# A change to a kernel

A Trainium2 kernel in Tile. Each change is traced through the code before it is run; then its result is given, and at the end why.

## The inputs

From the reference program:

~~~python
D_MODEL = 1024
BATCH = 1
SEQ = 512
DEPTH = 1
GRID_W = 64
PLE_DIM = 256
ATT_HEADS = 8
ATT_KV_HEADS = 2
HEAD_DIM = 128
Q_BLOCK = 128
ROPE_THETA = 10000.0
DN_HEADS = 8
DN_DK = 128
DN_DV = 128
CONV_K = 5
CHUNK = 64
EPS = 1e-6
ATT_W = ATT_HEADS * HEAD_DIM
KV_W = ATT_KV_HEADS * HEAD_DIM
DN_KW = DN_HEADS * DN_DK
DN_VW = DN_HEADS * DN_DV
IN_SIZES = (ATT_W, KV_W, KV_W, ATT_W,
            DN_KW, DN_KW, DN_VW, 2 * DN_HEADS, 2 * DN_HEADS, DN_VW,
            D_MODEL, D_MODEL)
IN_W = ATT_W + 2 * KV_W + ATT_W + 2 * DN_KW + DN_VW + 4 * DN_HEADS + DN_VW + 2 * D_MODEL
kernel_name = 'hybrid_gqa_axialrope_gated_deltanet_bidir_block'
_drawn_inputs = setup_inputs
def setup_inputs(seed: int = 0) -> dict:
    key = jax.random.key(seed)
    ks = jax.random.split(key, 20)
    nrm = lambda k, shape, scale: jax.random.normal(k, shape, jnp.float32) * scale
    gain = lambda k, shape: 1.0 + 0.02 * jax.random.normal(k, shape, jnp.float32)
    dt = jnp.exp(jax.random.uniform(ks[8], (DEPTH, 2, DN_HEADS), jnp.float32,
                                    math.log(1e-3), math.log(1e-1)))
    return {
        'x': nrm(ks[0], (BATCH, SEQ, D_MODEL), 1.0),
        'p': nrm(ks[1], (DEPTH, BATCH, SEQ, PLE_DIM), 1.0),
        'norm_pre': gain(ks[2], (DEPTH, D_MODEL)),
        'w_in': nrm(ks[3], (DEPTH, D_MODEL, IN_W), D_MODEL ** -0.5),
        'q_norm': gain(ks[4], (DEPTH, HEAD_DIM)),
        'k_norm': gain(ks[5], (DEPTH, HEAD_DIM)),
        'conv_w': nrm(ks[6], (DEPTH, CONV_K, 2 * DN_KW + DN_VW), CONV_K ** -0.5),
        'a_log': jnp.log(jax.random.uniform(ks[7], (DEPTH, 2, DN_HEADS), jnp.float32, 1.0, 16.0)),
        'dt_bias': dt + jnp.log(-jnp.expm1(-dt)),
        'dn_norm': gain(ks[9], (DEPTH, DN_DV)),
        'w_br_att': nrm(ks[10], (DEPTH, ATT_W, D_MODEL), ATT_W ** -0.5),
        'w_br_dn': nrm(ks[11], (DEPTH, DN_VW, D_MODEL), DN_VW ** -0.5),
        'w_out': nrm(ks[12], (DEPTH, D_MODEL, D_MODEL), D_MODEL ** -0.5),
        'norm_post': gain(ks[13], (DEPTH, D_MODEL)),
        'w_ple_proj': nrm(ks[14], (DEPTH, PLE_DIM, D_MODEL), PLE_DIM ** -0.5),
        'w_ple_gate': nrm(ks[15], (DEPTH, D_MODEL, D_MODEL), D_MODEL ** -0.5),
        'ple_norm': gain(ks[16], (DEPTH, D_MODEL)),
    }
def setup_inputs(seed=0):
    import zlib
    import numpy as np
    out = dict(_drawn_inputs(seed))
    spreads = {}
    factors = {'norm_pre': 2.885,
     'q_norm': 8.0,
     'k_norm': 8.0,
     'dn_norm': 14.5,
     'norm_post': 13.663,
     'ple_norm': 19.24}
    for name, (base, spread) in spreads.items():
        noise = np.random.default_rng([zlib.crc32(name.encode()), seed]).standard_normal(out[name].shape)
        drawn = base * np.exp(spread * noise) if base else spread * noise
        out[name] = __import__('jax').numpy.asarray(drawn.astype(out[name].dtype))
    for name, factor in factors.items():
        out[name] = (out[name] * factor).astype(out[name].dtype)
    return out
~~~

## The kernel

This version passes the check below. Parts that the changes do not touch are left out, as marked.

~~~python
import heapq
import numpy as np
import concourse.bass as bass
from concourse import mybir
from concourse.masks import make_identity
from concourse._compat import with_exitstack
F32 = mybir.dt.float32
F32R = mybir.dt.float32r
AF = mybir.ActivationFunctionType
ALU = mybir.AluOpType
AX = mybir.AxisListType
SYNC = mybir.DependencyInfo(mybir.DependencyClass.Sync, mybir.DependencyReason.DATA)
S = 512
NT = 4
D = 1024
EPS = 1e-6
SLABS = [(k, n) for k in ("dk", "dq", "dv", "dz", "az", "gA", "gB", "ydn", "yatt") for n in range(8)]
# ... lines 18 to 20 left out
class Event:
    def __init__(self):
        self.t = None
    def set(self, t):
        self.t = t
class Flow:
    def __init__(self, slots):
        self.now = 0.0
# ... lines 29 to 34 left out
    def spawn(self, gen, prio):
        ev = Event()
        self.n += 1
        self.parts.append([prio, self.n, gen, ("at", 0.0), ev])
        return ev
# ... lines 40 to 47 left out
    def slot(self, engs, dur, dep):
        t = max(self.now + 0.2, dep + 0.15)
        while True:
            at = [self.fit(e, dur, t) for e in engs]
            if all(a == t for a, _ in at):
                return t, [i for _, i in at]
            t = max(a for a, _ in at)
    def op(self, eng, dur, dep, fn, *a, **k):
        engs = eng if isinstance(eng, tuple) else (eng,)
        t, at = self.slot(engs, dur, dep)
# ... lines 58 to 77 left out
    def free(self, tag, t=None):
        self.slots[tag].append(self.now if t is None else t)
# ... lines 80 to 87 left out
    def flush(self):
        while self.later and self.later[0][0] <= self.now + 1e-9:
            _, _, fn, a, k = heapq.heappop(self.later)
            fn(*a, **k)
    def run(self):
        while self.parts:
# ... lines 94 to 114 left out
            except StopIteration as e:
                self.parts.remove(best)
                best[4].set(max(self.now, e.value or 0.0))
# ... lines 118 to 122 left out
        self.now = 1e9
# ... lines 124 to 133 left out
PR = dict(dec=8, dm1=8, y=7, conv=9, gate=0, kv=9, q=4, head=6, ple=1, prep=2, tab=1)
# ... lines 135 to 140 left out
LAND = "c2"
# ... lines 142 to 147 left out
def layer(ctx, tc, x, xT, pw0, wp1, wt, wba, wn, rows, qkn, hd16, npost, pnorm, dnorm, cs, out):
    nc = tc.nc
    pe, act, dve, pool, sync = nc.tensor, nc.scalar, nc.vector, nc.gpsimd, nc.sync
    caps = {"wraw": 2, "whi": 2, "wlo": 2, "f2": 5, "c2": 4, "blk": 3, "gi": 2, "go": 2, "mm": 5, "aux": 3}
    F = Flow({**caps, **{f"u{i}": 1 for i in range(17)}})
    op, free, spawn = F.op, F.free, F.spawn
    def link(later, ahead):
        tc.add_manual_dep(later.ins, ahead.ins.name, SYNC, reason="not beside each other")
    F.link = link
    def A(dur, dep, fn, *a, **k):
        return op("ACT", dur, dep, fn, *a, **k)
    def V(dur, dep, fn, *a, **k):
        return op("DVE", dur, dep, fn, *a, **k)
    def W(dur, dep, fn, *a, **k):
        return op(("DVE", "POOL"), dur, dep, fn, *a, **k)
# ... lines 163 to 171 left out
    def tile(tag, shape, dt=F32):
        cnt[0] += 1
        return sb.tile(list(shape), dt, tag=tag, bufs=caps.get(tag, 1), name=f"{tag}_{cnt[0]}")
# ... lines 175 to 178 left out
    def bank(tag, shape=(128, 512)):
        cnt[0] += 1
        return ps.tile(list(shape), F32, tag=tag, bufs=caps[tag], name=f"{tag}_{cnt[0]}")
# ... lines 182 to 187 left out
    def split(src, hi, lo, dep, n, sbuf=False, slow=False, soon=False):
        t = A(0.08 + n * 0.00085, dep, act.copy, hi, src)
        eng = "DVE"
        if sbuf:
            eng = ("DVE", "POOL")
            tv = F.slot(eng, n * 0.00113, t)[0] + n * 0.00113
            tp = F.slot(("POOL",), n * 0.00232, t)[0] + n * 0.00232
            if slow or tp < tv + (0.0 if soon else HOT if chains[0] else COOL):
                eng = "POOL"
        fn = (pool if eng == "POOL" else dve).tensor_sub
        t2 = op(eng, n * (0.00232 if eng == "POOL" else 0.00113), t, fn, lo, src, hi.bitcast(F32))
        return t, t2
# ... lines 200 to 205 left out
    ident = const([128, 128], "ident")
    make_identity(nc, ident)
# ... lines 208 to 215 left out
    pool.tensor_add(four, ident[:, 0:32], ident[:, 32:64])
    for i in (2, 3):
        pool.tensor_add(four, four, ident[:, 32 * i:32 * i + 32])
    two = four[0:64, :]
# ... lines 220 to 235 left out
    def rsqrt(n, dep, s, mul, eps, post=1.0, src=None):
        def fn():
            pool.tensor_scalar(out=s, in0=s if src is None else src, scalar1=mul, scalar2=eps, op0=ALU.mult, op1=ALU.add)
            power(s, s, -0.5)
            if post != 1.0:
                pool.tensor_scalar(out=s, in0=s, scalar1=post, scalar2=None, op0=ALU.mult)
        return G(0.65 + 0.17 * n + (0.2 if post != 1.0 else 0.0), dep, fn)
    cw = const([128, 128], "cw")
    dnn = const([128, 1], "dnn")
# ... lines 245 to 247 left out
    h_ev = [Event() for _ in range(8)]
# ... lines 249 to 259 left out
    def first_loads():
# ... lines 261 to 267 left out
        for t in range(NT):
# ... lines 269 to 271 left out
            if t == 1:
                tw = Q(4, 0.0, raw, wp1)
                for j in range(2):
                    ple["w", 1, j] = raw[:, j, :], tw
        wb = tile("f2", [128, 8, 32])
        load["wb"] = wb, Q(1, 0.0, wb, wba)
        first.set(F.now)
# ... lines 279 to 281 left out
        yield from fetch(names[:1])
# ... lines 283 to 285 left out
        load["dnn"] = Q(0.1, 0.0, dnn, dnorm.rearrange("(p o) -> p o", o=1))
        third.set(F.now)
    first, second_ev, third = Event(), Event(), Event()
    def first_splits():
# ... lines 290 to 296 left out
        def parts(src, dst, t):
            th = A(0.55, t, act.copy, dst[:, 0], src)
            return th, W(0.64, th, dve.tensor_sub, dst[:, 1], src, dst[:, 0].bitcast(F32))
# ... lines 300 to 319 left out
        load["tws"] = W(0.35, th, dve.tensor_sub, ws[:, :, 32:64], wb, ws[:, :, 0:32].bitcast(F32))
# ... lines 321 to 325 left out
        second_ev.set(F.now)
    def h_part():
# ... lines 328 to 334 left out
        rb = bank("aux", [128, 4, 128])
        for t in range(NT):
            yield "at", ts[t] + 0.15
            pe.matmul(rb[:, t, :], st[:, t:t + 1].to_broadcast([128, 128]), ident, start=True, stop=True)
# ... lines 339 to 342 left out
        def normed(k):
            xt, tx = load["xT", k // 2]
            xt = xt[:, k % 2, :]
            tk.append(V(0.75, max(tr, tx, load["cw"]), dve.scalar_tensor_tensor, out=xt, in0=xt,
                        scalar=cw[:, 120 + k:121 + k], in1=rb, op0=ALU.mult, op1=ALU.mult))
        normed(0)
        yield "at", max(F.now, load[names[0]][1] - 0.2)
        for k in range(8):
# ... lines 351 to 354 left out
            _, te = split(load["xT", k // 2][0][:, k % 2, :], hh(k), hl(k), tk[k], 512, True, slow=k % 2 == 1, soon=True)
            h_ev[k].set(te + 0.2)
# ... lines 357 to 360 left out
        G(0.1, load["dnn"], pool.tensor_scalar, out=dnn, in0=dnn, scalar1=0.5, scalar2=None, op0=ALU.mult)
# ... lines 362 to 365 left out
    def lend(u, kind, t0, t1):
# ... lines 367 to 369 left out
        tags = [f"{kind}{u}_{i}" for i in range(2 if kind == "raw" else 1)]
# ... lines 371 to 387 left out
    def fetch(names):
        for name in names:
# ... lines 390 to 400 left out
            fetched[name].set(F.now)
    def loader(names):
        for name in names:
# ... lines 404 to 424 left out
            _, tl = split(raw, hi, lo, t, 1024, True, soon=name is names[0])
            free(held["raw", name], tl)
            slab[name][0].set(tl + 0.2)
            slab[name][1] = (hi, lo)
    def gemm_t(name, mh=hh, ml=hl, need=None):
# ... lines 430 to 434 left out
        o = bank("mm")
# ... lines 436 to 445 left out
    def gemm_n(name, t, sh, sl_, ks=range(8), need=None, cols=slice(0, 512)):
        yield "get", "mm"
        n = cols.stop - cols.start
        o = bank("mm", [128, n])
# ... lines 450 to 461 left out
    def gemm_k(name, sh, sl_):
        o = []
        for t in range(NT):
            yield "get", "mm"
            o.append(bank("mm"))
# ... lines 467 to 479 left out
    GATES = {k: dram(f"gate_{k}", [8, 128, 512]) for k in ("az", "dz", "gA", "gB")}
    gate_ev = {}
    def gate_tail(kind, n, o):
# ... lines 483 to 485 left out
        if kind[0] != "g":
            ta = V(0.67, ta, dve.scalar_tensor_tensor, out=t, in0=t, scalar=1.0, in1=o, op0=ALU.add, op1=ALU.mult)
# ... lines 488 to 494 left out
    def gate_job(kind, n):
        o = yield from gemm_t((kind, n))
        gate_ev[kind, n] = spawn(gate_tail(kind, n, o), PR["gate"])
    def gate_in(kind, n, tag="gi"):
        while gate_ev[kind, n].t is None:
            yield "at", F.now + 1.0
        yield "ev", gate_ev[kind, n]
        yield "get", tag
        t = tile(tag, [128, 512])
        return t, Q(2, 0.0, t, GATES[kind][n])
# ... lines 505 to 510 left out
    def half_masks():
        M = tile("f2", [128, 4, 128])
# ... lines 513 to 522 left out
        for i, src in ((0, 1), (1, 0)):
            a = slice(src * 64, src * 64 + 64)
            t = G(0.25, t, pool.tensor_scalar, out=M[:, i + 2, a], in0=M[:, i, a], scalar1=-1.0, scalar2=0.0,
                  op0=ALU.mult, op1=ALU.add)
# ... lines 527 to 529 left out
    def decay():
# ... lines 531 to 536 left out
        pb = bank("mm")
# ... lines 538 to 547 left out
        baT = tile("f2", [128, 512])
# ... lines 549 to 552 left out
        pn = bank("mm", [128, 4, 32])
# ... lines 554 to 558 left out
        gv = bank("mm", [128, 5, 2, 4, 8])
# ... lines 560 to 578 left out
        tz = V(0.15, th, dve.tensor_scalar, out=zr, in0=z, scalar1=0.0, scalar2=None, op0=ALU.max)
        t = V(0.15, max(t, tz), dve.tensor_add, u, u, zr)
# ... lines 581 to 587 left out
        ph = bank("aux", [128, 4, 32])
# ... lines 589 to 593 left out
        ci = tile("f2", [128, 64])
# ... lines 595 to 601 left out
        pt = bank("aux", [128, 128])
        pe.transpose(pt[:64, :], ci, ident)
# ... lines 604 to 606 left out
        cr = tile("f2", [128, 128])
        ti = A(0.25, 0.0, act.copy, cr[:64, :], pt[:64, :])
# ... lines 609 to 612 left out
        dec_ev.set(F.now)
        yield "get", "aux"
        pc = bank("aux", [128, 6, 32])
# ... lines 616 to 620 left out
        te = V(0.15, te, dve.tensor_scalar, out=nec, in0=ex[:, 0], scalar1=-1.0, scalar2=None, op0=ALU.mult)
# ... lines 622 to 630 left out
    so = const([128, 2, 4, 4], "so")
    kT, qT, kn, nv = [None] * 2, [None] * 2, [None] * 2, [None] * 2
    def conv_silu2(po, row, y, dst):
        t = A(0.57, 0.0, act.activation, y, po, AF.Copy, scale=cw[:, row + 2 * 24:row + 2 * 24 + 1])
        for tap in (0, 1, 3, 4):
            s = tap - 2
            a, b = max(0, -s), 512 - max(0, s)
            t = V(0.75, t, dve.scalar_tensor_tensor, out=y[:, a:b], in0=po[:, a + s:b + s],
                  scalar=cw[:, row + tap * 24:row + tap * 24 + 1], in1=y[:, a:b], op0=ALU.mult, op1=ALU.add) - 0.1
        t2 = A(0.52, t + 0.1, act.activation, po, y, AF.Tanh, scale=0.5)
        t = V(0.68, t2, dve.scalar_tensor_tensor, out=dst, in0=po, scalar=1.0, in1=y, op0=ALU.add, op1=ALU.mult)
        free("mm", t)
        return t
    def transposed(src):
        yield "get", "mm"
        o = bank("mm", [128, 4, 128])
        for c in range(NT):
            pe.transpose(o[:, c, :], src[:, c * 128:(c + 1) * 128], ident)
        yield "pe", 0.436
        return o
    def sumsq(pt, dst, dep=0.0):
        yield "get", "f2"
        sq = tile("f2", [128, 4, 128])
        ta = A(0.5, dep, act.activation, sq, pt, AF.Square)
# ... lines 655 to 657 left out
    def small_blocks(src, dep):
        T = tile("f2", [128, 4, 4, 32])
        return T, V(0.64, dep, dve.transpose, T.rearrange("p a j q -> p j a q"), src)
    def turned(T, dep, name, dst):
        B = dram(name, [4, 32, 4, 128])
        tw = Q(2, dep, B.rearrange("P i a n -> (P i) a n"), T.rearrange("p a j q -> p a (j q)"))
        t = tw
        for a in range(4):
            t = Q(WIDE, tw, dst[32 * a:32 * a + 32].rearrange("p P j q -> p P (j q)"), B[:, :, a, :].rearrange("P i n -> i P n"))
        return tw, t
    def conv_tail(kind, hd, po, nke):
        g, h = hd // 4, hd % 4
        yield "get", "f2"
        y = tile("f2", [128, 512])
        if kind == "dv":
            yield "get", "f2"
            dst = tile("f2", [128, 512])
# ... lines 675 to 682 left out
        T, t = small_blocks(dst, t)
        if kind == "dv":
            free("f2", t)
            yield "get", LAND
            L = tile(LAND, [128, 4, 4, 32])
            tw, t = turned(T, t, f"B{kind}{hd}", L)
            free("f2", tw)
            yield "ev", nke
            yield "at", t - 0.5
            i_ = L.rearrange("p P j q -> p j P q")
            o_ = nv[g][:, :, h, :].rearrange("p j (P q) -> p j P q", P=4)
# ... lines 694 to 698 left out
            free(LAND, t)
            return t
        if kind == "dk":
            yield "get", LAND
            L = tile(LAND, [128, 4, 4, 32])
            tw, t2 = turned(T, t, f"B{kind}{hd}", L)
            spawn(land_k(hd, L, t2), PR["conv"])
            yield "at", t - 0.2
            yield "get", "f2"
            sq = tile("f2", [128, 4, 4, 32])
        else:
            sq = T
        ta = A(0.5, t, act.activation, sq, T, AF.Square)
        if kind == "dk":
            free("f2", max(ta, tw))
# ... lines 714 to 716 left out
    kn_ev = [Event() for _ in range(8)]
    def land_k(hd, L, t):
        yield "at", t - 0.5
        o = kn[hd // 4][:, :, hd % 4, :].rearrange("p j (P q) -> p j P q", P=4)
        t = either(t, ("ACT", 0.57, act.copy, o, L.rearrange("p P j q -> p j P q")), ("POOL", 0.7, pool.tensor_copy, o, L.rearrange("p P j q -> p j P q")))
        free(LAND, t)
        kn_ev[hd].set(t)
    def sums(kind, g):
        yield "at", F.now + 0.3
        yield "get", "mm"
        o = bank("mm", [128, 16])
# ... lines 728 to 731 left out
    def k_stats(g, evs, dec):
        for e in evs:
            yield "ev", e
        o = yield from sums("dk", g)
# ... lines 736 to 741 left out
        nj_ev[g].set(t)
# ... lines 743 to 745 left out
        return G(0.2, t, pool.tensor_scalar, out=nk[:, g], in0=nk[:, g], scalar1=0.5, scalar2=None, op0=ALU.mult)
    nj_ev = [Event(), Event()]
    def q_stats(g, evs):
        for e in evs:
            yield "ev", e
        o = yield from sums("dq", g)
# ... lines 752 to 757 left out
    def turn(key):
        begun[key] = begun.get(key, -1) + 1
        return begun[key]
    def conv_job(kind, hd):
        g = hd // 4
        nth = turn((kind, g))
# ... lines 764 to 774 left out
        o = yield from gemm_t((kind, hd))
        conv_ev[kind, hd] = spawn(conv_tail(kind, hd, o, stat_ev.get(("k", g))), PR["conv"])
        if nth == 3:
            evs = [conv_ev[kind, 4 * g + i] for i in range(4)]
            if kind != "dv":
                stat_ev[kind[1], g] = spawn(k_stats(g, evs, dec) if kind == "dk" else q_stats(g, evs), 4)
            conv_ready[kind, g].set(F.now)
# ... lines 782 to 788 left out
    def prep(g, d):
# ... lines 790 to 798 left out
        for c in range(NT):
# ... lines 800 to 816 left out
            else:
                t = A(0.57, W(0.68, t, exps2), act.activation, E, E, AF.Exp)
# ... lines 819 to 821 left out
        if away:
            t = max(tE[g, d, c] for c in range(NT))
            free("u16", t)
            spilled.set(F.now)
# ... lines 826 to 837 left out
        E_ev[g, d].set(F.now)
    spilled, sub_ev = Event(), Event()
    def phase_a(g):
# ... lines 841 to 852 left out
        for c in range(NT):
            cc = slice(c * 128, (c + 1) * 128)
            yield "get", "aux"
            kk = bank("aux", [128, 4, 128])
# ... lines 857 to 860 left out
            qk = bank("aux", [128, 4, 128])
# ... lines 862 to 882 left out
        for _ in range(3):
            yield "get", "blk"
        b, w, tt = (tile("blk", [128, 32, 32]) for _ in range(3))
        t = Q(4, max(tl + [t]), b, dB)
        yield "at", t - 0.5
        t = W(0.65, t, dve.tensor_scalar, out=w, in0=b, scalar1=-1.0, scalar2=None, op0=ALU.mult)
        t = W(0.15, t, dve.memset, w.rearrange("p a b -> p (a b)")[:, 0:1024:33], 1.0)
        def step(m):
            sh = [128, m, 31 - m]
            dve.tensor_tensor(out=tt[:, 0:m, 0:31 - m], in0=b[:, 0:m, m:m + 1].to_broadcast(sh),
                              in1=w[:, m:m + 1, m + 1:].to_broadcast(sh), op=ALU.mult)
            return dve.tensor_sub(w[:, 0:m, m + 1:], w[:, 0:m, m + 1:], tt[:, 0:m, 0:31 - m])
        chains[0] += 1
        if g == 0:
            sub_ev.set(F.now)
        for m in range(30, 0, -1):
            t = W(0.32 + 2 * m * (31 - m) * 0.00104, t - 0.1, step, m)
# ... lines 900 to 931 left out
        m1 = bank("aux", [128, 16, 32])
        for s in range(16):
            for d, P, Q_ in combos:
                pe.matmul(m1[r32(Q_), s, :], LT[d][r32(P), s, r32(Q_)], VT[d][r32(P), s, r32(P % 2)], start=True, stop=True)
# ... lines 936 to 944 left out
        v1 = bank("aux", [128, 16, 32])
        for s in range(16):
            for d, P, Q_ in combos:
                pe.matmul(v1[r32(P), s, :], M[r32(Q_), s, :], LT[d][r32(Q_), s, r32(Q_)], start=True, stop=True)
# ... lines 949 to 952 left out
        for d, P, Q_ in combos:
            t = V(0.62, 0.0, dve.tensor_scalar, out=LT[d][r32(P), :, r32(Q_)], in0=v1[r32(P)], scalar1=-1.0,
                  scalar2=None, op0=ALU.mult)
            t2 = V(0.6, t, dve.transpose, VT[d][r32(Q_), :, r32(P % 2)], LT[d][r32(P), :, r32(Q_)])
# ... lines 957 to 961 left out
        for i in range(2):
            yield "get", "aux"
            m2 = bank("aux", [128, 8, 64])
            for s in range(8):
                for d in range(2):
                    P, Q_ = r64[d], r64[1 - d]
                    pe.matmul(m2[Q_, s, :], LT[d][P, 8 * i + s, Q_], VT[d][P, 8 * i + s, :], start=True, stop=True)
# ... lines 969 to 976 left out
        for i in range(2):
            yield "get", "aux"
            v3 = bank("aux", [128, 8, 64])
            for s in range(8):
                for d in range(2):
                    P, Q_ = r64[d], r64[1 - d]
                    pe.matmul(v3[P, s, :], M2[Q_, 8 * i + s, :], LT[d][Q_, 8 * i + s, Q_], start=True, stop=True)
# ... lines 984 to 986 left out
            t = V(0.62, 0.0, dve.tensor_scalar, out=LT[0][r64[0], 8 * i:8 * i + 8, r64[1]], in0=v3[r64[0]], scalar1=-1.0,
                  scalar2=None, op0=ALU.mult)
# ... lines 989 to 992 left out
    oo = [None, None]
# ... lines 994 to 996 left out
    def phase_b(g, d, ae, st8):
# ... lines 998 to 1003 left out
        o = oo[g]
        tS = 0.0
        for s in range(NT):
            c = s if d == 0 else NT - 1 - s
            cc = slice(c * 128, (c + 1) * 128)
            if s > 0:
                yield "at", tS + 0.3
                yield "get", "aux"
                kS = bank("aux", [128, 4, 128])
# ... lines 1013 to 1017 left out
                t = heads(1.05, 0.0, lambda h, r=r, kS=kS, c=c: dve.scalar_tensor_tensor(
                    out=r[:, h, :], in0=kS[:, h, :], scalar=nec[:, d, c, 4 * g + h:4 * g + h + 1],
                    in1=nv[g][:, c, h, :], op0=ALU.mult, op1=ALU.add))
                free("aux", t)
                yield "get", "aux"
                oq = bank("aux", [128, 4, 128])
# ... lines 1024 to 1031 left out
            pw = bank("aux", [128, 4, 128])
            for h in range(4):
                pe.matmul(pw[:, h, :], Vm[g][d][:, 4 * c + h, :], r[:, h, :], start=True, stop=True)
            if s > 0:
                free("c2", F.now + 0.9)
            yield "pe", 0.9
            t = 0.0
            if s < NT - 1:
                yield "get", "f2"
                wd = tile("f2", [128, 4, 128])
                t = V(0.62, 0.0, dve.tensor_mul, wd, pw, bc(dj[:, g, d, c]))
            yield "get", "c2"
            w = tile("c2", [128, 4, 128])
            tw = A(0.5, 0.0, act.copy, w, pw)
            free("aux", max(t, tw))
            if s < NT - 1:
                yield "at", t + 0.3
                yield "get", "aux"
                pS = bank("aux", [128, 4, 128])
                for h in range(4):
                    pe.matmul(pS[:, h, :], kn[g][:, c, h, :], wd[:, h, :], start=True, stop=True)
                free("f2", F.now + 0.9)
                yield "pe", 0.9
                if s == 0:
                    tS = A(0.5, 0.0, act.copy, st8, pS)
                else:
                    tS = heads(1.05, 0.0, lambda h, pS=pS, c=c: dve.scalar_tensor_tensor(
                        out=st8[:, h, :], in0=st8[:, h, :], scalar=ex[:, 2, d, c, 4 * g + h:4 * g + h + 1],
                        in1=pS[:, h, :], op0=ALU.mult, op1=ALU.add))
                free("aux", tS)
            yield "at", tw + 0.3
            yield "get", "aux"
            oa = bank("aux", [128, 4, 128])
            for h in range(4):
                pe.matmul(oa[:, h, :], AT[g][d][:, 4 * c + h, :], w[:, h, :], start=True, stop=True)
            free("c2", F.now + 0.9)
            yield "pe", 0.9
            if (g, c) not in seen:
                t = A(0.5, 0.0, act.copy, o[:, c], oa)
            else:
                t = V(0.62, seen[g, c], dve.tensor_add, o[:, c], o[:, c], oa)
            free("aux", t)
            if s > 0:
                t = heads(1.05, t, lambda h, oq=oq, c=c: dve.scalar_tensor_tensor(
                    out=o[:, c, h, :], in0=oq[:, h, :], scalar=ex[:, 0, d, c, 4 * g + h:4 * g + h + 1],
                    in1=o[:, c, h, :], op0=ALU.mult, op1=ALU.add))
                free("aux", t)
            seen[g, c] = t
        return t
    def chain(g):
        ae = spawn(phase_a(g), 1)
        yield "ev", ae
        yield "get", f"u{(15, 14)[g]}"
        oo[g] = unit((15, 14)[g], [128, 4, 4, 128])
        yield "get", "blk"
        st8 = tile("blk", [128, 2, 4, 128])
        evs = [spawn(phase_b(g, d, ae, st8[:, d]), 1) for d in range(2)]
        for e in evs:
            yield "ev", e
        free("blk")
        for u in (((4, 7)[g], (5, 8)[g], (6, 9)[g], 10, 11, 12, LTu[g, 0], LTu[g, 1])):
            free(f"u{u}")
    ydh, ydl = [None, None], [None, None]
    y_ev = [Event(), Event()]
    def phase_y(g, be):
        yield "ev", be
        o = oo[g]
        for c in range(NT):
            _, t = yield from sumsq(o[:, c], so[:, g, c])
        a, b, f = so[:, g], rq[:, g], kinv[:, g]
        t = G(0.2, t, pool.tensor_mul, f, b, b)
        t = G(0.2, t, pool.tensor_mul, f, f, a)
        t = rsqrt(16, t, f, 1.0 / 128, EPS)
        t = G(0.2, t, pool.tensor_mul, f, f, b)
        for c in range(NT):
            def scaled(c=c):
                for h in range(4):
                    act.activation(o[:, c, h], o[:, c, h], AF.Copy, scale=f[:, c, h:h + 1])
            t = A(1.25, t, scaled)
        us = ((4, 5), (7, 8))[g]
        for u in us:
            yield "get", f"u{u}"
# ... lines 1114 to 1133 stand in the diff
        for u in (9, 10):
            yield "get", f"u{u}"
        ple["e"] = [unit(9 + half, [128, 4, 512]) for half in range(2)]
        for half in range(2):
            w, o = ple["wr"][half], []
            for j in range(2):
                tw = load["w", half, j]
                yield "at", max(load["p", j][1], tw[0]) + 0.2
                for t_ in range(NT):
                    cc = slice(t_ * 128, (t_ + 1) * 128)
                    if j == 0:
                        yield "get", "mm"
                        o.append(bank("mm"))
                    pe.matmul(o[t_], pT[:, 1, j, cc], w[:, 0, j, :], start=(j == 0), stop=False)
                    pe.matmul(o[t_], pT[:, 0, j, cc], w[:, 0, j, :], start=False, stop=False)
                    yield "pe", 0.454
                    if tw[1] + 0.1 > F.now:
                        yield "at", tw[1] + 0.1
                    pe.matmul(o[t_], pT[:, 0, j, cc], w[:, 1, j, :], start=False, stop=(j == 1))
                    yield "pe", 0.227
                    if j == 1:
                        yield from ple_out(t_, half, o[t_])
            free(f"u{7 + half}")
        free("u16")
    def ple_out(t_, half, o):
        e = ple["e"][half][:, t_, :]
        ta = either(0.0, ("ACT", 0.57, act.copy, e, o), ("DVE", 0.68, dve.tensor_copy, e, o))
        free("mm", ta)
        tq = Q(2, max(ta, EOUT), eD[t_, :, half * 512:half * 512 + 512], e)
        if t_ == NT - 1:
            free(f"u{9 + half}", tq)
        return
        yield
    sak = const([128, 4, 2], "sak")
    saq = const([128, 4, 8], "saq")
    akv, qbs, tabs = {}, {}, {}
    TAB = dram("TAB", [2, 128, 2, 512])
    tab_ev = Event()
    def make_tables():
        yield "ev", E_ev[0, 0]
        yield "ev", E_ev[0, 1]
        yield "get", "f2"
        qk_b = tile("f2", [128, 256])
        t = Q(1, 0.0, qk_b, qkn.rearrange("(o n) -> o n", o=1).broadcast_to([128, 256]))
        yield "get", "f2"
        cst = tile("f2", [128, 2, 4, 64])
        t = max(t, Q(2, 0.0, cst, cs))
        yield "get", "blk"
        tb = tile("blk", [128, 2, 4, 128])
        yield "at", t - 0.5
        for i in range(2):
            w = qk_b[:, i * 128:(i + 1) * 128]
            for half in range(2):
                ww = w[:, half * 64:half * 64 + 64].unsqueeze(1).to_broadcast([128, 4, 64])
                G(0.62, t, pool.tensor_mul, tb[:, 0, :, half * 64:half * 64 + 64], cst[:, 0], ww)
                t2 = G(0.62, t, pool.tensor_mul, tb[:, 1, :, half * 64:half * 64 + 64], cst[:, 1], ww)
            t = G(1.1, t2, pool.tensor_scalar, out=tb[:, 1, :, 64:128], in0=tb[:, 1, :, 64:128], scalar1=-1.0,
                  scalar2=0.0, op0=ALU.mult, op1=ALU.add)
            t = Q(4, t, TAB[i].rearrange("p a n -> p (a n)"), tb.rearrange("p a t n -> p (a t n)"))
        free("f2", t2)
        free("f2", t2)
        free("blk", t)
        late["TAB"] = t
        tab_ev.set(F.now)
    def rope_tables(i):
        yield "ev", tab_ev
        if i == 0:
            yield "get", "u16"
            tb = unit(16, [128, 2, 4, 128])
            t = Q(4, late["TAB"], tb.rearrange("p a t n -> p (a t n)"), TAB[i].rearrange("p a n -> p (a n)"))
            tb = [tb[:, 0], tb[:, 1]]
        else:
            yield "get", "gi"
            yield "get", "gi"
            tb = [tile("gi", [128, 4, 128]) for _ in range(2)]
            for j in range(2):
                t = Q(2, late["TAB"], tb[j].rearrange("p t n -> p (t n)"), TAB[i, :, j])
        tabs[i] = tb
        return t
    def rope(src, tb, t, nh, dst, dep):
# ... lines 1214 to 1223 left out
    def kv_tail(t, o, tev):
        akT, av = akv["k"], akv["v"]
        ta = A(0.35, 0.0, act.mul, av[:, 0, t, :], o[:, 256:512], 0.5)
        V(0.37, ta, dve.scalar_tensor_tensor, out=av[:, 1, t, :], in0=o[:, 256:512], scalar=0.5,
          in1=av[:, 0, t, :].bitcast(F32), op0=ALU.mult, op1=ALU.subtract)
        ks = o[:, 0:256].rearrange("p (h d) -> p h d", h=2)
        yield "get", "f2"
        sq = tile("f2", [128, 2, 128])
# ... lines 1232 to 1237 left out
        kr = tile("f2", [128, 2, 128])
        te = yield from rope(ks, tabs[1], t, 2, kr, tq)
        free("mm", te)
        te = W(0.35, max(te, ts), dve.tensor_mul, kr, kr, sak[:, t, :].unsqueeze(2).to_broadcast([128, 2, 128]))
        yield "at", te + 0.3
        yield "get", "aux"
        pt = bank("aux", [128, 2, 128])
        for h in range(2):
            pe.transpose(pt[:, h, :], kr[:, h, :], ident)
# ... lines 1247 to 1249 left out
        _, te = split(pt, akT[:, 0, :, cc], akT[:, 1, :, cc], F.now, 256)
# ... lines 1251 to 1253 left out
    def kv_job():
# ... lines 1255 to 1259 left out
        o = yield from gemm_k("kv", hh, hl)
        for t in range(NT):
            att_ev["kv", t] = spawn(kv_tail(t, o[t], tev), PR["kv"])
        spawn(k_done(), 5)
    def q_tail(b, t, o):
# ... lines 1265 to 1267 left out
        tq, ts = yield from sumsq(qs, sl_)
# ... lines 1269 to 1271 left out
        qr = tile("f2", [128, 4, 128])
        te = yield from rope(qs, tabs[0], t, 4, qr, tq)
# ... lines 1274 to 1276 left out
        pt = bank("aux", [128, 4, 128])
        for h in range(4):
            pe.transpose(pt[:, h, :], qr[:, h, :], ident)
# ... lines 1280 to 1282 left out
        _, te = split(pt, qh[:, :, cc], ql[:, :, cc], F.now, 512)
        free("aux", te)
        return max(te, ts) + 0.2
    def k_done():
        for t in range(NT):
            yield "ev", att_ev["kv", t]
        free("gi")
        free("gi")
    def q_job(b, qus):
# ... lines 1292 to 1296 left out
        o = yield from gemm_k(f"q{b}", hh, hl)
        for t in range(NT):
            att_ev[b, t] = spawn(q_tail(b, t, o[t]), PR["q"])
        if b == 1:
            spawn(q_done(), 4)
    def q_done():
# ... lines 1303 to 1307 left out
        for h in range(8):
            head_ev[h] = spawn(att_head(h), PR["head"] + 0.01 * h)
        att_start.set(F.now)
# ... lines 1311 to 1313 left out
    def att_head(h):
# ... lines 1315 to 1317 left out
        if h % 2 == 0:
            yield "get", "u16"
            pu = unit(16, [128, 4, 512])
            P = [pu[:, t, :] for t in range(NT)]
        else:
            P = []
            for t in range(NT):
                yield "get", "c2"
                P.append(tile("c2", [128, 512]))
        uz, tz = yield from gate_in("az", h)
        tp = []
        for t in range(NT):
            cc = slice(t * 128, (t + 1) * 128)
            yield "get", "aux"
            sc = bank("aux")
# ... lines 1333 to 1339 left out
            te = V(0.15, te, dve.tensor_scalar, out=bi, in0=mx, scalar1=rs, scalar2=-1.0, op0=ALU.mult, op1=ALU.mult)
            te = A(0.68, te, act.activation, P[t], sc, AF.Exp, bias=bi, scale=rs, accum_out=li)
            free("aux", te)
            te = V(0.15, te, dve.reciprocal, ri, li)
            tp.append(G(0.72, te, pool.tensor_scalar, out=P[t], in0=P[t], scalar1=ri, scalar2=0.0,
                        op0=ALU.mult, op1=ALU.add))
        yield "at", max(tp) + 0.3
        yield "get", "aux"
        po = bank("aux")
# ... lines 1349 to 1355 left out
        for kt in range(NT):
            yield "get", "mm"
            pt = bank("mm")
            for t in range(NT):
                pe.transpose(pt[:, t * 128:(t + 1) * 128], P[t][:, kt * 128:(kt + 1) * 128], ident)
# ... lines 1361 to 1363 left out
            _, tl = split(pt, pT[:, 0], pT[:, 1], F.now, 512)
# ... lines 1365 to 1388 left out
        t = V(0.66, tz, dve.tensor_mul, po, po, uz)
        free("gi", t)
        _, t = split(po, ya[b][0][:, hb, :], ya[b][1][:, hb, :], t, 512)
        free("aux", t)
        if turn(("head", b)) == 3:
            for u in ((9, 10), (11, 12))[b]:
                free(f"u{u}")
        if turn("head") == 7:
# ... lines 1397 to 1405 left out
    def ydn_pre(n, pre):
        pre.append((yield from gate_in("gB", n, "go")))
    def ydn_tail(n, o, pre):
        yield "ev", pre[0]
        th, tz = pre[1]
        t = V(0.68, max(F.now, tz), dve.scalar_tensor_tensor, out=th, in0=th, scalar=1.0, in1=o, op0=ALU.add, op1=ALU.mult)
# ... lines 1412 to 1415 left out
    def ydn_job(n):
        for e in y_ev:
# ... lines 1418 to 1420 left out
        o = yield from gemm_t(("ydn", n), sel(ydh), sel(ydl), ())
        mix_ev[n] = spawn(ydn_tail(n, o, pre), PR["gate"])
        if turn("ydn") == 7:
# ... lines 1424 to 1426 left out
    def yatt_tail(n, o, pre):
        yield "ev", pre[0]
        th, mb, tz, tb = pre[1]
        t = V(0.7, max(F.now, tz), dve.scalar_tensor_tensor, out=o, in0=th, scalar=1.0, in1=o, op0=ALU.add, op1=ALU.mult)
        free("gi", t)
# ... lines 1432 to 1435 left out
        t = V(0.68, t, dve.scalar_tensor_tensor, out=lo, in0=o, scalar=0.5, in1=hi.bitcast(F32),
              op0=ALU.mult, op1=ALU.subtract)
        free("mm", t)
        return t + 0.2
    def yatt_pre(n, pre):
        th, tz = yield from gate_in("gA", n)
# ... lines 1442 to 1445 left out
        pre.append((th, mb, tz, tb))
    def yatt_job(n):
        yield "ev", att_start
        if turn(("yatt", n // 4)) == 0:
# ... lines 1450 to 1454 left out
        o = yield from gemm_t(("yatt", n), sel(ya, 0), sel(ya, 1), [head_ev[h] for h in range(8)])
        att_ev["mix", n] = spawn(yatt_tail(n, o, pre), 5)
        if turn("yatt") == 7:
# ... lines 1458 to 1461 left out
    def first_sum(t, i, dep):
        return G(0.2, dep, pool.tensor_scalar, out=fs[:, t, i:i + 1], in0=fs[:, t, i:i + 1], scalar1=1.0 / D, scalar2=EPS,
                 op0=ALU.mult, op1=ALU.add)
    def rms_stat(t, i, dep):
        rs, a, b = (fs[:, t, j:j + 1] for j in (i + 2, i, i + 1))
        def fn():
            pool.tensor_scalar(out=rs, in0=b, scalar1=1.0 / D, scalar2=a, op0=ALU.mult, op1=ALU.add)
            power(rs, rs, -0.5)
        return rs, G(0.8, dep, fn)
    def vec_load(name, src, scale=1.0):
# ... lines 1472 to 1477 left out
        if scale != 1.0:
            yield "at", t - 0.5
            t = G(1.5, t, pool.tensor_scalar, out=v, in0=v, scalar1=scale, scalar2=0.0, op0=ALU.mult, op1=ALU.add)
# ... lines 1481 to 1483 left out
        sq = tile("f2", [128, 512])
# ... lines 1485 to 1491 left out
    def out1_tail(t, o, need):
        xa, tx = x1[t]
        yield "get", "f2"
        sq = tile("f2", [128, 512])
# ... lines 1496 to 1501 left out
        for half, src in enumerate((late["mx0"][:, t, :], o)):
            hs = slice(half * 512, half * 512 + 512)
            tr = (V if half else W)(0.68, tr, dve.scalar_tensor_tensor, out=xa[:, hs], in0=src, scalar=rs, in1=xa[:, hs],
                   op0=ALU.mult, op1=ALU.add)
# ... lines 1506 to 1509 left out
            pt = bank("aux", [128, 4, 128])
            for j in range(4):
                k = half * 4 + j
                pe.transpose(pt[:, j, :], xa[:, k * 128:(k + 1) * 128], ident)
            yield "pe", 0.436
            cc = slice(t * 128, (t + 1) * 128)
            _, te = split(pt, x1Th[half][:, :, cc], x1Tl[half][:, :, cc], F.now, 512)
            free("aux", te)
        return te + 0.2
    def out_job(half, us):
# ... lines 1520 to 1532 left out
        for t in range(NT):
            o = yield from gemm_n(f"out{half}", t, sel(mxh), sel(mxl), yatt_order, "mix")
# ... lines 1535 to 1543 left out
    def pg_tail(half, t, o, need):
# ... lines 1545 to 1548 left out
        tz = V(0.7, max(ta, te), dve.scalar_tensor_tensor, out=o, in0=o, scalar=1.0, in1=e, op0=ALU.add, op1=ALU.mult)
        free("go", tz)
        yield "get", "c2"
        sq = tile("c2", [128, 512])
        ts = A(0.66, tz, act.activation, sq, o, AF.Square, scale=0.5, accum_out=fs[:, t, 3 + half:4 + half])
# ... lines 1554 to 1556 left out
        tz = V(0.66, ts, dve.tensor_mul, z, o, late["pno"][:, half * 512:half * 512 + 512])
        if half == 0:
            free("mm", tz)
            first_sum(t, 3, ts)
            return tz
        rs, tr = rms_stat(t, 3, ts)
        tr = max(tr, tz)
        xa = x1[t][0]
        n = 512
        for a in range(0, D, n):
            zz = late["z0"][:, t, a:a + n] if a < 512 else o[:, a - 512:a - 512 + n]
            tr = (W if a < 512 else V)(0.05 + n * 0.00124, tr, dve.scalar_tensor_tensor, out=xa[:, a:a + n], in0=zz, scalar=rs,
                   in1=xa[:, a:a + n], op0=ALU.mult, op1=ALU.add)
# ... lines 1570 to 1572 left out
    def pg_last(t, half, ob, ev):
# ... lines 1574 to 1576 left out
        tz = V(0.4, max(ta, late["te"]), dve.scalar_tensor_tensor, out=ob, in0=ob, scalar=1.0, in1=e[:, n], op0=ALU.add,
               op1=ALU.mult)
        sq = late["sq"]
        i = (4, 6)[half]
        ts = A(0.42, tz, act.activation, sq[:, n], ob, AF.Square, scale=0.5, accum_out=fs[:, t, i:i + 1])
        tz = V(0.38, ts, dve.tensor_mul, ob, ob, late["pno"][:, 512 + half * 256:768 + half * 256])
        if half == 0:
            late["half"] = G(0.2, ts, pool.tensor_scalar, out=fs[:, t, 4:5], in0=fs[:, t, 4:5], scalar1=1.0 / D,
                             scalar2=fs[:, t, 3:4], op0=ALU.mult, op1=ALU.add)
            late["ob"] = ob
            return tz
        yield "ev", ev
        rs, a, b = fs[:, t, 5:6], fs[:, t, 4:5], fs[:, t, 6:7]
        def fn():
            pool.tensor_scalar(out=rs, in0=b, scalar1=1.0 / D, scalar2=a, op0=ALU.mult, op1=ALU.add)
            power(rs, rs, -0.5)
        tr = max(tz, G(0.8, max(ts, late["half"]), fn))
        xa = x1[t][0]
        z0 = late["z0"][:, t, :]
        for z, at, f in ((late["ob"], 512, V), (ob, 768, V), (z0[:, 0:256], 0, W), (z0[:, 256:512], 256, W)):
            x_ = xa[:, at:at + 256]
            tr = f(0.4, tr, dve.scalar_tensor_tensor, out=x_, in0=z, scalar=rs, in1=x_, op0=ALU.mult, op1=ALU.add)
            Q(1, tr, out[t * 128:(t + 1) * 128, at:at + 256], x_, act if at in (512, 0) else sync)
        return tr
    def pg_job(half, us):
# ... lines 1602 to 1610 left out
        for t in range(NT):
            yield "ev", att_ev["x1", t]
            if half == 0 or t < NT - 1:
                o = yield from gemm_n(f"pg{half}", t, sel(x1Th), sel(x1Tl))
                spawn(pg_tail(half, t, o, late["pno_ev"]), 5)
        if half == 1:
            t, ev = NT - 1, None
            for i in range(2):
                o = yield from gemm_n("pg1", t, sel(x1Th), sel(x1Tl), cols=slice(i * 256, i * 256 + 256))
# ... lines 1620 to 1624 left out
    def warm_up():
        yield "at", 1.3
        yield "get", "mm"
        o = bank("mm", [128, 128])
        while F.now < WARM:
            pe.transpose(o, ident, ident)
# ... lines 1631 to 1637 left out
    dec = spawn(decay(), PR["dec"])
    ch0 = spawn(chain(0), 1)
    def second():
# ... lines 1641 to 1643 left out
        y1.set(F.now)
    y1 = Event()
    spawn(second(), 1)
    spawn(phase_y(0, ch0), PR["y"])
    spawn(phase_y(1, y1), PR["y"])
    spawn(ple_part(), 6)
    for g in range(2):
        for d in ((0, 1), (1, 0))[g]:
            spawn(prep(g, d), (1, PR["prep"])[g])
    spawn(make_tables(), PR["tab"])
# ... lines 1654 to 1667 left out
    jobs = [job(w.rstrip("0123456789"), *([int(w[-1])] if w[-1].isdigit() else []))
            for w in ORDER.split()]
# ... lines 1670 to 1682 left out
    before = sorted(((w[:-1], int(w[-1])) for w in OUT0.split()), key=names.index)
# ... lines 1684 to 1689 left out
    def rest():
        yield "ev", third
        yield from fetch(names[1:])
# ... lines 1693 to 1696 left out
    def stream():
        for j in jobs:
            yield from j[0](*j[1:])
    spawn(stream(), 10)
    F.run()
def _layout(inputs):
# ... lines 1703 to 1705 left out
    aq, ak, av, az, dq, dk, dv, db, da, dz, ga, gb = (w[:, offs[i]:offs[i + 1]] for i in range(12))
# ... lines 1707 to 1710 left out
    src = {"az": az, "dq": dq, "dk": dk, "dv": dv, "dz": dz, "gA": ga, "gB": gb,
# ... lines 1712 to 1720 left out
    rows = np.concatenate([f["conv_w"][0].reshape(120, 128), f["norm_pre"][0].reshape(8, 128)]).T
# ... lines 1722 to 1728 left out
    pT = f["p"][0, 0].T.reshape(2, 128, 512)
    wpp = f["w_ple_proj"][0].reshape(2, 128, 2, 512).transpose(1, 0, 2, 3)
    pw0 = np.stack([pT, wpp[:, :, 0].transpose(1, 0, 2)], 2)
    return {"x": f["x"][0], "xT": f["x"][0].T.reshape(4, 2, 128, 512).transpose(0, 2, 1, 3), "pw0": pw0, "wp1": wpp[:, :, 1], "wt": wt, "wba": wba, "wn": wn,
            "rows": rows, "qkn": qkn, "hd16": hd16, "npost": f["norm_post"][0], "pnorm": f["ple_norm"][0],
            "dnorm": f["dn_norm"][0], "cs": cs}
def kernel(**inputs):
    import concourse.bacc as _bacc
    import concourse.tile as _tile
    from concourse.bass_utils import run_bass_kernel_spmd as _run
# ... lines 1739 to 1749 left out
~~~

## The check

Each version is built for the chip and then run in the instruction-level simulator with its race detector on. The run must end, and the outputs must be finite and agree with the reference within bounds. A version can fail by a data race, a semaphore race, a deadlock, NaN or inf, wrong values, a read of memory that it has not written, or a refusal by the build. The simulator fills memory that was never written with NaN and refuses most reads of bytes that still belong to an earlier tile. Tile gives a tile its slot at its first write; tiles of one tag take their slots in the order in which the code first writes them, while other ready work may be reordered; a deadlock over slots is found when the kernel is built.

## Change 1, to the kernel above

~~~diff
--- before.py
+++ after.py
@@ -1114,20 +1114,29 @@
         ydh[g] = unit(us[0], [128, 4, 512], F32R)
         ydl[g] = unit(us[1], [128, 4, 512], F32R)
         yield "at", t + 0.3
-        for h in range(4):
-            zt, tz = yield from gate_in("dz", 4 * g + h)
-            yield "at", tz - 1.0
-            yield "get", "mm"
-            pt = bank("mm")
-            for c in range(NT):
-                pe.transpose(pt[:, c * 128:(c + 1) * 128], o[:, c, h, :], ident)
-            yield "pe", 0.436
-            t = V(0.68, tz, dve.scalar_tensor_tensor, out=pt, in0=pt, scalar=dnn, in1=zt, op0=ALU.mult, op1=ALU.mult)
-            free("gi", t)
-            _, t = split(pt, ydh[g][:, h, :], ydl[g][:, h, :], t, 512)
-            free("mm", t)
-        free(f"u{(15, 14)[g]}")
-        y_ev[g].set(t + 0.2)
+        evs = [spawn(y_head(g, h, t), PR["y"] + 0.01 * h) for h in range(4)]
+        for e in evs:
+            yield "ev", e
+        y_ev[g].set(F.now)
+    def y_head(g, h, t):
+        yield "get", "f2"
+        T = tile("f2", [128, 4, 4, 32])
+        t = V(0.64, t, dve.transpose, T.rearrange("p a c i -> p c a i"), oo[g][:, :, h, :])
+        if turn(("yT", g)) == 3:
+            free(f"u{(15, 14)[g]}", t + 1.5)
+        yield "get", LAND
+        L = tile(LAND, [128, 4, 4, 32])
+        tw, t = turned(T, t, f"By{g}{h}", L)
+        free("f2", tw)
+        yield "at", t - 2.0
+        zt, tz = yield from gate_in("dz", 4 * g + h)
+        z_ = zt.rearrange("p (c P i) -> p c P i", c=4, P=4)
+        t = W(0.7, max(t, tz), dve.scalar_tensor_tensor, out=z_, in0=L.rearrange("p P c i -> p c P i"), scalar=dnn, in1=z_,
+              op0=ALU.mult, op1=ALU.mult)
+        free(LAND, t)
+        _, t = split(zt, ydh[g][:, h, :], ydl[g][:, h, :], t, 512, sbuf=True)
+        free("gi", t)
+        return t + 0.2
     def ple_part():
         yield "ev", second_ev
         pT = ple["pT"]
~~~

### Trace

1. The diff, in order.
   - The head loop of `phase_y` goes. With it go the "mm" bank `pt`, four `pe.transpose` calls per head, the DVE product into PSUM, the PSUM `split`, and the free of u15/u14.
   - Four spawned `y_head` parts and a wait on their events replace it.
   - `y_head` takes an "f2" tile `T` [128,4,4,32], transposes with DVE, and frees u15/u14 at the fourth turn.
   - It takes a `LAND` ("c2") tile `L` and goes through DRAM `By{g}{h}` with `turned`.
   - It loads the dz gate into "gi", multiplies in place, and splits into `ydh[g][:, h, :]` and `ydl[g][:, h, :]`.

2. Does the block transpose give the layout that `turned` expects? In `small_blocks` the source is [128,512], read as j, a, q, and the output view is `p a j q -> p j a q`. Here the source is `oo[g][:, :, h, :]`, [128,4,128], read in order c, then 128 columns. The output view `p a c i -> p c a i` has shape [128,4,4,32]. Both sides hold 512 elements per partition. Block (c,a) in quadrant P gives `T[32P+i, a, c, q] = o[32P+q, c, h, 32a+i]`. For P=0, c=0, a=0, i=1, q=2, `T[1,0,0,2]` holds token 2, channel 1. For P=3, c=3, a=3, i=31, q=0, `T[127,3,3,0]` holds token 3*128+96, channel 127. The layout is the one of the conv path.

3. The DRAM trip: `B` is viewed as `(P i) a n`, with n = 32c+q. The read loop runs a = 0..3 with `dst[32*a:32*a+32]` taking `B[:, :, a, :]` as `i P n`. So `L[32a+i, P, c, q] = B[P,i,a,32c+q] = o[32P+q, c, h, 32a+i]`. Each read fills 32 partitions times 512 elements, and four reads fill all 128. No byte of `L` is left unwritten. The partition step lies in dim 0 on each SBUF side. The Trainium skill's DMA page says that a later SBUF dim must not step partitions, and none does.

4. Does the product pair the right elements? `zt` is [128,512] with channel on the partition and token c*128+32P+i on the free axis; `z_` views it as p, c, P, i. `L.rearrange("p P c i -> p c P i")` at (32a+i', c, P, q) is token c*128+32P+q, channel 32a+i'. The scalar `dnn` is per partition, which is the channel. The old code computed `pt[channel, c*128+token] * dnn * zt`, so the product is the same. An index slip is ruled out for first, middle (c=1, P=2, q=5: token 197) and last elements.

5. Operand legality. The product has three free dims on `L` with strides 32, 128, 1, and `z_` is contiguous. The Trainium skill's page on DVE operands names a layout of three 3-D patterns; the SBUF page keeps the channel count apart from the step pairs, so three free dims fit. Both SBUF tensors start at partition 0, so the different-quadrant hang of the VectorE page does not arise. In place `out=z_`, `in1=z_` is element for element the same address. The transpose is fp32, SBUF to SBUF, 32x32 blocks with both dims multiples of 32. Nothing here touches PSUM, so a possible POOL choice in `split(..., sbuf=True)` is allowed; its operands `zt`, hi and lo are all SBUF.

6. Is u15 (or u14) released before a head has read `oo[g]`? `turn(("yT", g))` returns 0,1,2,3, and the free comes only at 3, after the fourth transpose is placed. The four placements have the same duration 0.64 and the same dependency, and `slot` starts from `max(self.now + 0.2, dep + 0.15)`, which never falls. An earlier call thus gets an earlier or equal fit, so all four end by the t of the last. The free carries `t + 1.5`. The later stages read `T`, not `oo`, so a next tile in that unit need only come after the four transposes. The key is a tuple not printed elsewhere. This closes.

7. Do the readers of `T`, `L` and `zt` finish before the slots go? `free("f2", tw)` follows the DRAM write, which is the only reader of `T`. `free(LAND, t)` follows the product, its only reader. `free("gi", t)` follows the sub, the last reader of `zt`. Tile adds the semaphores for all of these, including the write and read of `B`. The names `By00` to `By13` differ from `Bdk0` and `Bdv0`. The sizes are 4*4*32*4 = 2048 bytes, equal to the largest printed tiles of "f2" and "c2"; SBUF does not grow.

8. Can the slots form a cycle? A head holds `T` while getting "c2", and `L` while getting "gi"; after "gi" it gets nothing else. Up to four `L` tiles can fill "c2". `phase_b` of group 1 holds an "aux" bank while it gets "c2", so it waits for a head. Heads then need "gi", which `rope_tables(1)` can hold twice until `k_done`, while `kv_tail` needs "aux". A chain heads → gi → kv → aux → phase_b → c2 → heads is thinkable.

9. That chain tested: it needs all four "c2" slots held by the heads or by others waiting, both "gi" slots held by the tables, and all three "aux" banks held by parts of `phase_b` or by others waiting. Two directions can each hold `pw` and `oq`, so aux can fill. The `ORDER` string that places the kv job and the hidden `conv_ready` waits decide whether the tables are held at that time, and these are left out. The printed lines do not establish the cycle; it stays a residual risk.

10. `gate_in` reads `gate_ev[kind, n]`, whose time is set only when the gate job has run. Heads now run side by side, so head 3 might ask earlier than before. Against this, `yield "at", t - 2.0` puts the request after a transpose, a DRAM write and nearly all of four reads. The place of the dz jobs in `ORDER` is left out, so nothing can be shown either way.

11. Completion: each head returns `t + 0.2`, and `run` sets its event to `max(self.now, e.value)`. `phase_y` waits for all four and sets `y_ev[g]` to `F.now`. `ydn_job` loops over `y_ev`, so its matmuls are emitted after the writes of `ydh` and `ydl`. The removed waits concerned only "mm" and PE and leave nothing exposed.

12. Weighing: the data map, the operands, the unit release and the handover close. The riskiest new access is the strided read of `L` after the four-part DRAM turn; it closes on `dst[32 * a:32 * a + 32]` covering all partitions and on the matching `p c P i` views. What remains is the slot chain of step 9, possible but not shown. The forecast is a pass, with deadlock as the leading alternative.

Verdict before the run: it passes the check (chance of passing: 77 in 100).

### Result

The version was refused by the build.

~~~text
AssertionError: scalar_tensor_tensor: in0 lowers to [[512, 128], [32, 4], [128, 4], [1, 32]], which has 3 free dimensions of more than one element; the compiler back end takes at most two besides the partition dimension (contiguous dimensions merge: slice or rearrange the operand so that they do, or issue one scalar_tensor_tensor per outer index) (the compiler back end: "ScalarTensorTensor instruction requires 2D or 3D inputs")
  line 1710, in layer: F.run()
  line 112, in run: self.flush()
  line 91, in flush: fn(*a, **k)
  line 70, in f: self.shut = end, fn(*a, **k)
~~~

## Why change 1 failed

Another version passed the same check. Against the failing version:

~~~diff
--- before.py
+++ after.py
@@ -1130,9 +1130,12 @@
         free("f2", tw)
         yield "at", t - 2.0
         zt, tz = yield from gate_in("dz", 4 * g + h)
-        z_ = zt.rearrange("p (c P i) -> p c P i", c=4, P=4)
-        t = W(0.7, max(t, tz), dve.scalar_tensor_tensor, out=z_, in0=L.rearrange("p P c i -> p c P i"), scalar=dnn, in1=z_,
-              op0=ALU.mult, op1=ALU.mult)
+        t = max(t, tz)
+        def gated():
+            for c in range(NT):
+                z_ = zt[:, c * 128:c * 128 + 128].rearrange("p (P i) -> p P i", P=4)
+                dve.scalar_tensor_tensor(out=z_, in0=L[:, :, c, :], scalar=dnn, in1=z_, op0=ALU.mult, op1=ALU.mult)
+        t = W(1.05, t, gated)
         free(LAND, t)
         _, t = split(zt, ydh[g][:, h, :], ydl[g][:, h, :], t, 512, sbuf=True)
         free("gi", t)
~~~

The product reads `L` through `in0=L.rearrange("p P c i -> p c P i")`. `L` is [128, 4, 4, 32], so a partition row is 512 elements, P steps by 128, c by 32 and i by 1. In the order c, P, i the operand is [[512, 128], [32, 4], [128, 4], [1, 32]], exactly as the message prints it. c does not merge with P (one step of c is 32, while a full run of P covers 4*128 = 512), and P does not merge with i (128 against 32). Three free dimensions remain, and the message states the deciding rule: `scalar_tensor_tensor` takes at most two besides the partition dimension. The output and `in1`, both `z_`, are contiguous and would merge.

The repair replaces the call by a loop over c. `L[:, :, c, :]` is [[512, 128], [128, 4], [1, 32]], with two free dimensions, and `z_` covers columns c*128 to c*128+128. The four calls together write the same 512 products per partition, so the repair cures the fault and keeps the arithmetic. The rule comes from the message; its ground is the compiler back end's "requires 2D or 3D inputs".

On a chip. The build refuses this version, so no program exists and nothing reaches a chip.

The trace in hindsight. Step 5 went wrong: "The Trainium skill's page on DVE operands names a layout of three 3-D patterns; the SBUF page keeps the channel count apart from the step pairs, so three free dims fit." The layout `s3s3d3_tt` was taken to allow three free dimensions and to govern this instruction; neither was checked. The message counts the partition dimension among the three.

The passing kernel gave a hint. The four-index reorder of `L` stands there on `act.copy` and `pool.tensor_copy`, while the printed `scalar_tensor_tensor` calls in `phase_b` go head by head on slices such as `kS[:, h, :]`. That suggests caution but does not prove the limit.

Step 6 says the start in `slot` "never falls" and rests the order of the four transposes on it; `F.now` may grow, but `fit` is not printed, so this was assumed. Step 8's possible slot cycle did not occur in the build of the passing version, which keeps the same tags. Steps 2 to 4 hold.

To carry over. When a change feeds a rearranged view to `scalar_tensor_tensor`, write each operand as [step, count] pairs, merge contiguous ones, and require at most two free dimensions besides the partition dimension.
